# A change to a kernel

A Trainium2 kernel in raw Bass. Each change is traced through the code before it is run; then its result is given, and at the end why.

## The inputs

From the reference program:

~~~python
D_MODEL = 1024
BATCH = 1
SEQ = 256
DEPTH = 1
N_HEADS_DIL = 6
N_HEADS_MOBA = 6
N_HEADS_MEM = 4
N_HEADS_MIX = N_HEADS_DIL + N_HEADS_MOBA + N_HEADS_MEM
HEAD_DIM = D_MODEL // N_HEADS_MIX
W_DIL = N_HEADS_DIL * HEAD_DIM
W_MOBA = N_HEADS_MOBA * HEAD_DIM
W_MEM = N_HEADS_MEM * HEAD_DIM
MIX_WIDTH = W_DIL + W_MOBA + W_MEM
IN_WIDTH = 3 * W_DIL + 3 * W_MOBA + W_MEM
DIL_CONFIGS = ((128, 1), (512, 4), (2048, 16))
BAND_BLOCK = 128
MOBA_BLOCK = 256
MOBA_TOPK = 3
MOBA_QBLOCK = 128
MEM_LEN = 256
PEER_HEADS = 8
PEER_NKEYS = 128
PEER_EXPERTS = PEER_NKEYS * PEER_NKEYS
PEER_TOPK = 16
PEER_DKEY = 256
PEER_CHUNK = 128
RMS_EPS = 1e-6
NEG_INF = -1e30
DEPTH_2 = 2
RW_HEADS = 8
RW_HEAD = 64
RW_DIM = RW_HEADS * RW_HEAD
RW_LORA_W = 64
RW_LORA_A = 64
RW_LORA_G = 128
RW_SPLITS = [RW_DIM, 2 * RW_DIM, 3 * RW_DIM, 3 * RW_DIM + RW_LORA_W,
             3 * RW_DIM + RW_LORA_W + RW_LORA_A]
SG_GROUPS = 4
SG_CHUNK = 128
SG_GROUP_DIM = 128
AB_MIX_DIM = RW_DIM + SG_DIM
def setup_inputs(seed=0):
    out = dict(first_inputs(seed))
    for name, value in second_inputs(seed + 1).items():
        if name != "x":
            out[name + "_2"] = value
    return out
def setup_inputs(seed=0):
    import zlib
    import numpy as np
    out = dict(_drawn_inputs(seed))
    spreads = {}
    factors = {'qg_dil': 3.283,
     'kg_dil': 3.652,
     'qg_moba': 3.013,
     'kg_moba': 2.864,
     'qg_mem': 2.923,
     'kg_mem': 2.816,
     'og_dil': 2.992,
     'og_moba': 2.738,
     'og_mem': 3.03,
     'rw_w2_2': 5.317,
     'rw_a0_2': 3.235,
     'rw_k_k_2': 4.996,
     'rw_k_a_2': 4.716,
     'rw_gn_g_2': 8.0,
     'rw_gn_b_2': 8.0,
     'sg_ln_g_2': 8.0,
     'sg_ln_b_2': 8.0,
     'mla_q_norm_2': 8.0,
     'mla_kv_norm_2': 8.0,
     'moe_b_group_2': 4.831,
     'moe_b_expert_2': 8.0}
    for name, (base, spread) in spreads.items():
        noise = np.random.default_rng([zlib.crc32(name.encode()), seed]).standard_normal(out[name].shape)
        drawn = base * np.exp(spread * noise) if base else spread * noise
        out[name] = jnp.asarray(drawn.astype(out[name].dtype))
    for name, factor in factors.items():
        out[name] = (out[name] * factor).astype(out[name].dtype)
    return out
~~~

## The kernel

This version passes the check below. Parts that the changes do not touch are left out, as marked.

~~~python
from collections import deque
from contextlib import ExitStack, contextmanager
import math
import numpy as np
import concourse.bass as bass
from concourse import mybir
ALU = mybir.AluOpType
ACT = mybir.ActivationFunctionType
F32 = mybir.dt.float32
F32R = mybir.dt.float32r
U32 = mybir.dt.uint32
AX = mybir.AxisListType.X
P = 128
S = 256
NT = S // P
D = 1024
DC = D // P
MASKED = -1e32
HD = 64
H_DIL, H_MOBA, H_MEM = 6, 6, 4
H_MIX = H_DIL + H_MOBA + H_MEM
IN_W = 3 * HD * (H_DIL + H_MOBA) + HD * H_MEM
N_ALIBI = H_DIL + H_MOBA
SLOPES = [2.0 ** (-8.0 * (i + 1) / N_ALIBI) for i in range(N_ALIBI)]
PH, PK, TOPK = 8, 128, 16
RW_H, RW_N, CH = 8, 64, 64
NCH = S // CH
HP = RW_H // 2
NG2 = NCH * HP
SG = 4
MLA_H, MLA_NOPE, MLA_ROPE, MLA_V = 16, 64, 32, 64
MLA_QK = MLA_NOPE + MLA_ROPE
XA_H, XA_D = 4, 256
# ... lines 34 to 46 left out
def shape_constants():
    t = np.arange(S)
    dist = (t[:, None] - t[None, :]).astype(np.float32)
    causal = dist >= 0
# ... lines 51 to 57 stand in the diff
    c["window_keys"] = np.concatenate([row + W * np.arange(NE, dtype=np.float32)[None, :],
                                       row + LATE_KEY + W * np.arange(LATE, dtype=np.float32)[None, :]], 1)
# ... lines 60 to 69 stand in the diff
    pack = lambda m: m.reshape(NT, P, half).transpose(1, 0, 2).reshape(P, NT * half)
    c["cos"], c["sin"] = pack(np.cos(ang)), pack(np.sin(ang))
# ... lines 72 to 77 left out
    head = np.arange(HP)[None, :] * 2 + np.arange(P)[:, None] // RW_N
# ... lines 79 to 82 left out
    at, parts, n = {}, [], 0
    for k, v in c.items():
        v = np.ascontiguousarray(v, dtype=np.float32)
        at[k] = (n, v.shape[1])
        n += v.shape[1]
        parts.append(v)
# ... lines 89 to 96 stand in the diff
            ("gn_g", "rw_gn_g_2", P, HP), ("gn_b", "rw_gn_b_2", P, HP), ("sg_b", "sg_b_2", P, SG),
            ("q_norm", "mla_q_norm_2", P, 2), ("kv_norm", "mla_kv_norm_2", P, 2)]
def column_places():
    at, n = {}, 0
    for name, _, _, cols in vector_columns():
        at[name] = (n, cols)
# ... lines 103 to 106 left out
        self.sem = nc.alloc_semaphore(name=name)
        self.count = self.start = 0
    def up(self, n=1):
        self.count += n
        return self.sem
    def at(self, n):
        return self.start + n
    def repeated(self, times, each):
        self.count += (times - 1) * each
class WeightStream:
# ... lines 117 to 122 left out
        self.at, self.turn, self.places = {}, {}, {}
# ... lines 124 to 146 left out
    def load(self, sp):
        n = self.issued
        i, _ = self.next.popleft()
        self.next.append((i, n))
        self.at[n], self.places[n] = i, self.memory(i)
        self.used[i] += 1
        self.turn[n] = self.used[i]
        self.issued += 1
        src = self.sources[n]
        flat = self.slot(n)[:, 0:math.prod(src.shape[1:])]
        dst = (flat.rearrange("p (c n) -> p c n", n=src.shape[2]) if len(src.shape) == 3 else
               flat.rearrange("p (g m n) -> p g m n", g=src.shape[1], m=src.shape[2]))
        sp.dma_start(dst, src).then_inc(self.landed[i].up(16), 16)
    def wait_landed(self, pe, n):
        pe.wait_ge(self.landed[self.at[n]].sem, 16 * self.turn[n])
# ... lines 162 to 166 left out
    def prefetch(self, sp, end, first, freed):
        while self.ready(end):
            old = self.next[0][1]
            if old is not None and old >= first:
                sp.wait_ge(self.k.products.sem, self.k.products.at(freed[old]))
            self.load(sp)
class Kernel:
    def __init__(self, nc, dram, ctx):
        self.nc, self.dram, self.ctx, self.allocated = nc, dram, ctx, 0
        self.signals = []
        def signal(name):
            self.signals.append(Signal(nc, name))
            return self.signals[-1]
        self.products = signal("products")
        self.dve_evacuated = signal("dve_evacuated")
        self.act_evacuated = signal("act_evacuated")
        self.dve_step = signal("dve_step")
        self.act_step = signal("act_step")
        self.small_loaded = signal("small_loaded")
# ... lines 186 to 191 stand in the diff
        self.turned_copied = signal("turned_copied")
        self.heads_ready = signal("heads_ready")
        self.heads_scaled = signal("heads_scaled")
# ... lines 195 to 224 left out
        self.norms_rooted = signal("norms_rooted")
        self.norms_ready = signal("norms_ready")
        self.norms_applied = signal("norms_applied")
# ... lines 228 to 252 left out
        self.ps = ctx.enter_context(nc.psum_tensor("banks", [P, 8, 512], F32))
        self.streams = [WeightStream(self, n) for n in (FIRST_SLOTS, SLOTS)]
        self.stream = self.streams[0]
        self.const_at, _ = shape_constants()
        self.col_at, ncols = column_places()
        self.cols_sb = self.sb("columns", [P, ncols])
        self.ident = self.sb("identity", [P, P])[:, :]
# ... lines 260 to 263 left out
    def sb(self, name, shape, dt=F32, ctx=None):
        self.allocated += 1
        return (ctx or self.ctx).enter_context(self.nc.sbuf_tensor(f"{name}_{self.allocated}", shape, dt))
    @contextmanager
    def stage(self):
        with self.nc.Block() as block:
            yield block
        for s in self.signals:
            s.start = s.count
    def const(self, name, rows=P):
        a, n = self.const_at[name]
        return self.dram["consts"][0:rows, a:a + n]
    def col(self, name, i, rows=P):
        a, _ = self.col_at[name]
        return self.cols_sb[0:rows, a + i:a + i + 1]
    def cols(self, name, rows=P):
        a, n = self.col_at[name]
        return self.cols_sb[0:rows, a:a + n]
    def v(self, ins):
        ins.then_inc(self.dve_step.up(), 1)
        self.nc.vector.wait_ge(self.dve_step.sem, self.dve_step.count)
# ... lines 285 to 287 left out
def load_small(k, pairs, wait=True):
    with k.stage() as block:
        @block.sync
        def _(sp):
            if not k.stream.issued:
                if pairs and k.stream is k.streams[0]:
                    sp.wait_ge(k.small_loaded.sem, k.small_loaded.at(16 * len(pairs)))
                k.stream.prefetch(sp, 0, 0, {})
        @block.scalar
        def _(act):
            for dst, src in pairs:
                act.dma_start(dst, src).then_inc(k.small_loaded.up(16), 16)
            if wait:
                act.wait_ge(k.small_loaded.sem, k.small_loaded.at(16 * len(pairs)))
def run_products(k, units, tiles=(0, 0), beside=None):
# ... lines 303 to 305 left out
    for tile, _, who, copies in units:
# ... lines 307 to 315 left out
        def _(sp):
            k.stream.prefetch(sp, tiles[1], tiles[0], freed)
            if beside:
                beside[2](sp)
# ... lines 320 to 349 left out
def mm(k, out, lhsT, rhs, start=True, stop=True):
    return k.nc.tensor.matmul(out, lhsT, rhs, start=start, stop=stop)
def copy_out(k, out, rows, cols, scale=None, cols0=0, rows0=0):
    def go(eng, ps):
        src = ps[rows0:rows0 + rows, cols0:cols0 + cols]
# ... lines 355 to 362 left out
def token_products(k, xT, kc, tile, cols, c0, width, out, who=None, copy=None):
    units = []
    for tt in range(NT):
        def prod(ps, kk, tt=tt):
# ... lines 367 to 370 left out
        units.append((tile, [lambda ps, kk=kk, prod=prod: prod(ps, kk) for kk in range(kc)],
                      who or "va"[tt % 2], [cp]))
# ... lines 373 to 377 left out
def turn(k, src, n, outT, gain=None, pt=P, tiles=NT):
    units = []
    for c in range(n):
        trs = [lambda ps, c=c, tt=tt: k.nc.tensor.transpose(ps[:, tt * pt:(tt + 1) * pt],
# ... lines 382 to 386 left out
def row_rsqrt(k, jobs, eps):
    nc = k.nc
    with ExitStack() as c:
        sq = k.sb("squares", [P, 2048], ctx=c)
        with k.stage() as block:
# ... lines 392 to 403 left out
            def _(act):
                for n, (_, out) in enumerate(jobs):
                    act.wait_ge(k.dve_step.sem, k.dve_step.at(3 * (n + 1)))
                    nc.scalar.activation(out, out, ACT.Sqrt).then_inc(k.act_step.up(), 1)
def scale_groups(k, jobs):
    with k.stage() as block:
        @block.vector
        def _(dve):
            for rows, f in jobs:
                p, g, w = rows.shape
                k.nc.vector.tensor_tensor(rows, rows, f.unsqueeze(2).to_broadcast([p, g, w]),
                                          ALU.mult).then_inc(k.dve_step.up(), 1)
def layer_norm(k, x, gb, eps=1e-5):
    nc = k.nc
    with ExitStack() as c:
# ... lines 419 to 421 left out
        with k.stage() as block:
            @block.scalar
            def _(act):
                for tt in range(NT):
                    act.wait_ge(k.dve_step.sem, k.dve_step.at(4 * (tt + 1)))
                    nc.scalar.activation(rs[:, tt, :], rs[:, tt, :], ACT.Sqrt).then_inc(k.act_step.up(), 1)
            @block.vector
            def _(dve):
# ... lines 430 to 438 left out
                for tt in range(NT):
                    dve.wait_ge(k.act_step.sem, k.act_step.at(tt + 1))
# ... lines 441 to 542 stand in the diff
            return k.nc.vector.scalar_tensor_tensor(out=x[:, tt, c0:c0 + width], in0=x[:, tt, c0:c0 + width],
                                                    scalar=alpha, in1=ps[:, 0:width], op0=ALU.mult, op1=ALU.add)
        return go
    return at
def project_residual(k, xT, kc, first, x, alpha):
    units = []
    for j in range(2):
        units += token_products(k, xT, kc, first + j, 512, 0, 512, None, "v", residual(k, x, alpha, 512 * j, 512))
    run_products(k, units, (first, first + 2))
def first_block_attention(k, x, tiles):
    nc, sb = k.nc, k.sb
    with ExitStack() as c:
        proj = sb("projections", [P, NT, IN_W], ctx=c)
        kv = sb("memory_kv", [P, NT, 2 * HD * H_MEM], ctx=c)
        with ExitStack() as c2:
# ... lines 558 to 566 left out
            for src, dst, at, gain in ((x, xT, 0, "g_mix"), (mem, memT, NT, "g_memtok")):
                with k.stage() as block:
                    @block.vector
                    def _(dve):
                        for tt in range(NT):
                            nc.vector.tensor_scalar(y[:, tt, :], src[:, tt, :], f[:, at + tt:at + tt + 1], None,
                                                    ALU.mult).then_inc(k.dve_step.up(), 1)
                turn(k, y, DC, dst, lambda ch, gain=gain: k.col(gain, ch))
            units = []
            for j in range(IN_W // 512):
                units += token_products(k, xT, DC, tiles["w_in"] + j, 512, 0, 512,
# ... lines 578 to 589 stand in the diff
            for n, (src, c0, g) in enumerate(((proj, 0, 12), (proj, 3 * wd, 12), (proj, 6 * wd, 4), (kv, 0, 4))):
                g0 = (0, 12, 24, 28)[n]
                jobs.append((src[:, tt, c0:c0 + g * HD].rearrange("p (g w) -> p g w", g=g), gf[:, tt, g0:g0 + g]))
# ... lines 593 to 638 stand in the diff
             lambda a, b, t, i: v.max_index(i[:, 0:8], t[:, 0:8], a),
# ... lines 640 to 642 left out
    for step in steps:
        for item in lists:
            step(*item).then_inc(k.dve_step.up(), 1)
        v.wait_ge(k.dve_step.sem, k.dve_step.count)
def peer_routing(k, hT, tiles, slots_T):
    nc, sb = k.nc, k.sb
    with ExitStack() as c:
# ... lines 650 to 658 left out
        sc = sb("sub_scores", [P, 2, NT, PH, PK], ctx=c)
# ... lines 660 to 678 left out
        rows = sb("slot_rows", [P, NT, 3, PH * TOPK], ctx=c)
# ... lines 680 to 728 left out
        kv = [(sb("xa_k_T", [P, DC, S], ctx=c), sb("xa_v", [P, NT, D], ctx=c)) for _ in range(2)]
        load_small(k, [(memT[:, :, :], k.dram["mem_2_T"])])
        units = []
        for layer, (k_T, v_rows) in enumerate(kv):
# ... lines 733 to 752 left out
def peer_gates(k, slots_T, gates, raw):
    nc = k.nc
    GRP = 4
# ... lines 756 to 763 left out
            def _(sp):
                for key in range(2):
                    for which in range(2):
                        load_key(k, sp, raw, which, key, key)
# ... lines 768 to 809 left out
            def _(pe):
                for b in range(BUF):
                    outer(pe, b, b, False)
                with pe.Fori(1, turns) as i:
                    for b in range(BUF):
                        outer(pe, BUF * i + b, b, True)
                k.products.repeated(turns - 1, BUF)
# ... lines 817 to 830 left out
    src = k.dram[("peer_u_T", "peer_v_rows")[which]][bass.ds(key, 1)].rearrange("a p n -> p (a n)")
# ... lines 832 to 841 left out
            def _(act):
                nc.scalar.activation(hT_high[:, :, :], hT[:, :, :], ACT.Copy).then_inc(k.act_ready.up(), 1)
            @block.vector
            def _(dve):
                dve.wait_ge(k.act_ready.sem, k.act_ready.at(1))
                nc.vector.tensor_tensor(hT_low[:, :, :], hT[:, :, :], hT_high[:, :, :],
                                        ALU.subtract).then_inc(k.dve_step.up(), 1)
# ... lines 849 to 990 left out
    nc, sb = k.nc, k.sb
# ... lines 992 to 1002 left out
                def _(dve):
                    for tt in range(NT):
                        nc.vector.tensor_scalar(y[:, tt, :], x[:, tt, :], f[:, tt:tt + 1], None,
                                                ALU.mult).then_inc(k.dve_step.up(), 1)
# ... lines 1007 to 1022 left out
def store(k, pairs, wait=True):
    with k.stage() as block:
        @block.scalar
        def _(act):
            for dst, src in pairs:
                act.dma_start(dst, src).then_inc(k.rows_stored.up(16), 16)
            if wait:
                act.wait_ge(k.rows_stored.sem, k.rows_stored.at(16 * len(pairs)))
def rwkv_and_gating(k, tiles, hT, cat_T, scratch):
    nc, sb = k.nc, k.sb
# ... lines 1033 to 1045 left out
def rw_shape(k, shapes, name, rows=P):
    a = k.const_at[name][0] - k.const_at[RW_SHAPES[0]][0]
    return shapes[0:rows, a:a + k.const_at[name][1]]
def halves(half):
    return slice(half * 64, (half + 1) * 64)
def rwkv_front(k, tiles, hT, cat_T, scratch, AR, rows, decay_end, bonus_v, gates_T, gained_T, shapes, early, late):
    nc, sb = k.nc, k.sb
    VN, BN, KN = rows
    RATE = math.exp(-0.5)
    t0 = tiles["ab_in"]
    flat = lambda t: t.rearrange("p a b -> p (a b)")
# ... lines 1057 to 1078 left out
        squares = Kt[:, :, :].rearrange("p m (g n) -> p (m g) n", n=P)
        wide = lambda t: t.unsqueeze(2).to_broadcast([P, NT * SG, P])
# ... lines 1081 to 1092 left out
            def _(sp):
                k.stream.prefetch(sp, t0 + 6, t0, freed)
# ... lines 1095 to 1433 left out
    nc, sb = k.nc, k.sb
# ... lines 1435 to 1437 left out
        T, TT, X, Y, tmp = (sb(f"rw_{n}", [P, NG2, CH], ctx=c) for n in (
            "inverse", "inverse_T", "level_product", "Y_rows", "Y_scratch"))
# ... lines 1440 to 1443 left out
        eye = sb("rw_identity", [P, CH], ctx=c)
# ... lines 1445 to 1447 left out
        flat = lambda t: t.rearrange("p a b -> p (a b)")
# ... lines 1449 to 1514 left out
                def turned(ci):
                    pe.wait_ge(k.y_normed.sem, k.y_normed.at(ci + 1))
                    if ci:
                        pe.wait_ge(k.y_taken.sem, k.y_taken.at(ci))
                    heads(7, 0, lambda h, m: Y[h, ci * HP + m, :], lambda h, m: k.ident[h, h], True, True
                          ).then_inc(k.y_turned.up(), 1)
# ... lines 1521 to 1631 left out
def mla(k, x, hT, tiles, load_norm):
    nc, sb = k.nc, k.sb
    with ExitStack() as c:
        q_T = sb("mla_q_T", [MLA_QK, MLA_H, S], ctx=c)
        k_T = sb("mla_k_T", [MLA_QK, MLA_H, S], ctx=c)
        kv = sb("mla_kv", [P, NT, 2048], ctx=c)
        with ExitStack() as c2:
# ... lines 1639 to 1641 left out
            t0 = tiles["mla_in"]
# ... lines 1643 to 1645 left out
            jobs = [(p[:, tt, 256 * i:256 * (i + 1)].unsqueeze(1), f[:, tt, i:i + 1])
# ... lines 1647 to 1664 left out
            with k.stage() as block:
                @block.vector
                def _(dve):
                    v = nc.vector
                    for tt in range(NT):
# ... lines 1670 to 1682 left out
                        v.tensor_copy(kf[:, tt, :, MLA_NOPE:], ks.to_broadcast([P, MLA_H, MLA_ROPE])
                                      ).then_inc(k.dve_step.up(), 1)
                        v.tensor_copy(kf[:, tt, :, 0:MLA_NOPE], kv[:, tt, :].rearrange(
                            "p (h w) -> p h w", h=MLA_H)[:, :, 0:MLA_NOPE]).then_inc(k.dve_step.up(), 1)
            units = []
            for src, dst, who, s in ((q, q_T, "v", MLA_QK ** -0.5), (kf, k_T, "a", None)):
                for h in range(0, MLA_H, 2):
                    def piece(tt, hh, src=src):
                        if src is q:
                            return q[:, tt, hh * MLA_QK:(hh + 1) * MLA_QK]
                        return kf[:, tt, hh, :]
                    trs = [lambda ps, a=a, tt=tt, h=h, piece=piece: nc.tensor.transpose(
                        ps[0:MLA_QK, a * S + tt * P:a * S + (tt + 1) * P], piece(tt, h + a), k.ident)
                        for a in range(2) for tt in range(NT)]
# ... lines 1697 to 1711 stand in the diff
    t0 = tiles[f"xa{layer}"]
    with ExitStack() as c:
# ... lines 1714 to 1720 stand in the diff
            for m in range(4):
                u = feature_products(k, hT, DC, t0 + j, 512, m * P, P, [(q_T[:, 4 * j + m, :], 0, P)], "va"[m % 2])
# ... lines 1723 to 1734 stand in the diff
    first = tiles[f"moe{layer}"]
    with ExitStack() as c:
# ... lines 1737 to 1742 left out
        with ExitStack() as c2:
            NL = NG + NE
            w, bias, iota, ones = router
            lg = sb("router_logits", [P, NT, NL], ctx=c2)
            g8 = sb("group_logits", [P, NT, 8], ctx=c2)
            top = sb("router_top", [P, NT, 8], ctx=c2)
# ... lines 1749 to 1858 left out
                def _(pool):
                    nc.gpsimd.memset(rows_T[:, :, PAIRS:], 0.0).then_inc(k.act_step.up(), 1)
                    pool.wait_ge(k.act_step.sem, k.act_step.at(1))
# ... lines 1862 to 1943 left out
    for ch in range(DC):
# ... lines 1945 to 1949 left out
        last = k.nc.tensor.transpose(ps[:, m * P:(m + 1) * P], hidden_chunk(hid, m), k.ident)
# ... lines 1951 to 1958 left out
    for tt in range(NT):
# ... lines 1960 to 1982 left out
        def _(pool):
            for e in range(NE):
                at = pool.value_load(starts[0:1, e:e + 1], min_val=0, max_val=PAIRS)
                if e >= 2:
                    pool.wait_ge(k.up_products.sem, k.up_products.at(e - 1))
                nc.gpsimd.tensor_copy(b.window[:, e % 2, :, :],
                                      rows_T[:, :, bass.ds(at, W)]).then_inc(k.window_ready.up(), 1)
# ... lines 1990 to 2075 left out
    landed, rows_in, gate, up, silu_in, gated, turned, copied, down, evacuated, parted, shared, combined = (
        nc.alloc_semaphore(name=f"late_{n}_{layer}") for n in
        ("landed", "rows_in", "gate", "up", "silu_in", "gated", "turned", "copied", "down", "evacuated", "parted",
         "shared", "combined"))
# ... lines 2080 to 2159 left out
        def _(dve):
            for tt in range(NT):
                for half in range(2):
                    xs = x[:, tt, half * 512:(half + 1) * 512]
                    k.nc.vector.scalar_tensor_tensor(out=xs, in0=xs, scalar=alpha, in1=k.ps[:, 2 * tt + half, :],
                                                     op0=ALU.mult, op1=ALU.add).then_inc(k.dve_step.up(), 1)
def second_block(k, tiles, out):
    nc, sb = k.nc, k.sb
# ... lines 2168 to 2220 left out
        def columns(w, width=512):
# ... lines 2222 to 2226 left out
        st, tiles = k.stream, {}
        tiles["w_in"] = st.add(columns(wt("w_in")))
        tiles["w_mem_kv"] = st.add(columns(wt("w_mem_kv")))
        tiles["w_out"] = st.add(columns(wt("w_out")))
# ... lines 2231 to 2255 left out
def laid_out(inputs):
# ... lines 2257 to 2261 left out
    a["peer_v_rows"] = np.ascontiguousarray(np.asarray(inputs["peer_v"])[0].reshape(PK, PK, D).transpose(1, 0, 2))
    a["sg_ws_T"] = np.ascontiguousarray(np.asarray(inputs["sg_ws_2"])[0].transpose(2, 0, 1))
# ... lines 2264 to 2270 stand in the diff
    return a
def kernel(**inputs):
# ... lines 2273 to 2285 left out
~~~

## The check

Each version is built for the chip and then run in the instruction-level simulator with its race detector on. The run must end, and the outputs must be finite and agree with the reference within bounds. A version can fail by a data race, a semaphore race, a deadlock, NaN or inf, wrong values, a read of memory that it has not written, or a refusal by the build. The simulator fills memory that was never written with NaN and refuses most reads of bytes that still belong to an earlier tile.

## Change 1, to the kernel above

~~~diff
--- before.py
+++ after.py
@@ -51,7 +51,6 @@
     idist = dist.astype(np.int64)
     count = ((causal & (idist <= 128)).astype(np.float32) + (causal & (idist % 4 == 0))
              + (causal & (idist % 16 == 0))).astype(np.float32)
-    rows = lambda m: m.reshape(NT, P, S).transpose(1, 0, 2).reshape(P, NT * S)
     c = {}
     c["ident"] = np.eye(P, dtype=np.float32)
     row = (np.arange(P) % W).astype(np.float32)[:, None]
@@ -60,10 +59,15 @@
     c["iota"] = np.tile(np.arange(PAIRS + P, dtype=np.float32), (P, 1))
     c["ones"] = np.ones((P, P), np.float32)
     c["before"] = (np.arange(P)[:, None] < np.arange(P)[None, :]).astype(np.float32)
-    c["dist_moba"] = rows(np.where(causal, -dist, MASKED))
-    c["dist_dil"] = rows(np.where(count > 0, -dist, MASKED))
-    c["count"] = rows(count)
-    c["causal"] = rows(np.where(causal, 0.0, MASKED))
+    seen = lambda m: np.concatenate([m[0:P, 0:P], m[P:S, :]], 1)
+    c["dist_moba"] = seen(np.where(causal, -dist, MASKED))
+    c["dist_dil"] = seen(np.where(count > 0, -dist, MASKED))
+    c["log_count"] = seen(np.log(np.maximum(count, 1.0)))
+    group = np.arange(DC) // 3
+    of_group = (group[:, None] == np.arange(3)) / np.array([384.0, 384.0, 256.0])
+    c["group_of"] = np.tile(of_group.reshape(1, DC * 3), (P, 1))
+    c["group_rows"] = np.kron(np.eye(P, 3), np.ones((1, P)))
+    c["causal"] = seen(np.where(causal, 0.0, MASKED))
     half = MLA_ROPE // 2
     inv = 10000.0 ** (-np.arange(half, dtype=np.float32) / half)
     ang = (t[:, None].astype(np.float32) * inv[None, :]).astype(np.float32)
@@ -89,8 +93,8 @@
     return at, np.concatenate(parts, 1)
 def vector_columns():
     return [("g_mix", "g_mix", P, DC), ("g_memtok", "g_memtok", P, DC), ("g_ffn", "g_ffn", P, DC),
-            ("qg_dil", "qg_dil", HD, 1), ("kg_dil", "kg_dil", HD, 1), ("qg_moba", "qg_moba", HD, 1),
-            ("kg_moba", "kg_moba", HD, 1), ("qg_mem", "qg_mem", HD, 1), ("kg_mem", "kg_mem", HD, 1),
+            ("qg_dil", "qg_dil", P, 1), ("kg_dil", "kg_dil", P, 1), ("qg_moba", "qg_moba", P, 1),
+            ("kg_moba", "kg_moba", P, 1), ("qg_mem", "qg_mem", P, 1), ("kg_mem", "kg_mem", P, 1),
             ("og_dil", "og_dil", P, 3), ("og_moba", "og_moba", P, 3), ("og_mem", "og_mem", P, 2),
             ("mu", "ab_mu_2", P, 14), ("w0", "rw_w0_2", P, HP), ("a0", "rw_a0_2", P, HP),
             ("k_k", "rw_k_k_2", P, HP), ("k_a", "rw_k_a_2", P, HP), ("r_k", "rw_r_k_2", P, HP),
@@ -186,6 +190,10 @@
         self.scores_ready = signal("scores_ready")
         self.scores_read = signal("scores_read")
         self.shift_ready = signal("shift_ready")
+        self.diags_ready = signal("diags_ready")
+        self.heads_taken = signal("heads_taken")
+        self.biases_ready = signal("biases_ready")
+        self.group_squares = signal("group_squares")
         self.exps_ready = signal("exps_ready")
         self.probs_ready = signal("probs_ready")
         self.probs_turned = signal("probs_turned")
@@ -441,102 +449,139 @@
                     k.v(nc.vector.reciprocal(rs[:, tt, :], rs[:, tt, :]))
                     k.v(nc.vector.scalar_tensor_tensor(out=x[:, tt, :], in0=x[:, tt, :], scalar=rs[:, tt, :],
                                                        in1=gb[:, 1, :], op0=ALU.mult, op1=ALU.add))
-def attention(k, heads, dv):
+def attention(k, heads, pairs_out, beside=lambda pool, h: None):
     nc, H = k.nc, len(heads)
+    plain = [head[3][0] == "plain" for head in heads]
+    at0 = lambda h, tt: tt * (S if plain[h] else P)
+    width = lambda h, tt: S if plain[h] or tt else P
+    wide = len(heads[0][2](0)) > 1
+    SCORES, TURNS = 4, 4
     with ExitStack() as c:
-        sc = k.sb("scores", [P, 3, NT, S], ctx=c)
-        pT = k.sb("probs_T", [P, 2, 2, S], ctx=c)
+        sc = k.sb("scores", [P, SCORES, 2 * S], ctx=c)
+        pT = k.sb("probs_T", [P, TURNS, 2, S], ctx=c)
+        diag = k.sb("inverse_sums", [P, 2, NT, P], ctx=c)
         top = k.sb("row_max", [P, H, NT], ctx=c)
         den = k.sb("row_sum", [P, H, NT], ctx=c)
+        piece = lambda h, tt: sc[:, h % SCORES, at0(h, tt):at0(h, tt) + width(h, tt)]
+        score = lambda h, tt: k.ps[:, h % SCORES, at0(h, tt):at0(h, tt) + width(h, tt)]
         with k.stage() as block:
             @block.tensor
             def _(pe):
-                for i in range(H + 3):
-                    if i < H:
-                        q, kt, _, _, _ = heads[i]
-                        if i >= 2:
-                            pe.wait_ge(k.scores_read.sem, k.scores_read.at(i - 1))
-                        for tt in range(NT):
-                            for n in range(len(q)):
-                                last = mm(k, k.ps[:, i % 2, tt * S:(tt + 1) * S], q[n][:, tt * P:(tt + 1) * P],
-                                          kt[n], n == 0, n == len(q) - 1)
-                        last.then_inc(k.scores_ready.up(), 1)
-                    h = i - 2
-                    if 0 <= h < H:
-                        pe.wait_ge(k.probs_ready.sem, k.probs_ready.at(h + 1))
-                        if h >= 2:
-                            pe.wait_ge(k.turned_copied.sem, k.turned_copied.at(h - 1))
-                        for kt2 in range(2):
-                            for tt in range(NT):
-                                last = nc.tensor.transpose(k.ps[:, 2 + h % 2, kt2 * S + tt * P:kt2 * S + (tt + 1) * P],
-                                                           sc[:, h % 3, tt, kt2 * P:(kt2 + 1) * P], k.ident)
-                        last.then_inc(k.probs_turned.up(), 1)
-                    h = i - 3
-                    if 0 <= h < H:
-                        pe.wait_ge(k.turned_copied.sem, k.turned_copied.at(h + 1))
-                        if h >= 2:
-                            pe.wait_ge(k.heads_scaled.sem, k.heads_scaled.at(NT * (h - 1)))
-                        for tt in range(NT):
-                            for kt2 in range(2):
-                                last = mm(k, k.ps[:, 4 + h % 2, tt * 256:tt * 256 + dv],
-                                          pT[:, h % 2, kt2, tt * P:(tt + 1) * P], heads[h][2](kt2),
-                                          kt2 == 0, kt2 == 1)
-                        last.then_inc(k.heads_ready.up(), 1)
+                def scores(i):
+                    if i >= SCORES:
+                        pe.wait_ge(k.exps_ready.sem, k.exps_ready.at(NT * (i - SCORES + 2)))
+                    for tt in range(NT):
+                        for n in range(len(heads[i][0])):
+                            for h in (i, i + 1):
+                                q, kt = heads[h][0][n], heads[h][1][n]
+                                last = mm(k, score(h, tt), q[:, tt * P:(tt + 1) * P], kt[:, 0:width(h, tt)],
+                                          n == 0, n == len(heads[i][0]) - 1)
+                                if tt == NT - 1 and n == len(heads[i][0]) - 1:
+                                    last.then_inc(k.scores_ready.up(), 1)
+                def turned(h):
+                    pe.wait_ge(k.diags_ready.sem, k.diags_ready.at(h + 1))
+                    if h >= 2:
+                        pe.wait_ge(k.turned_copied.sem, k.turned_copied.at(h - 1))
+                    for tt in range(NT):
+                        for kt in range(width(h, tt) // P):
+                            last = mm(k, k.ps[:, 4 + h % 2, kt * S + tt * P:kt * S + (tt + 1) * P],
+                                      piece(h, tt)[:, kt * P:(kt + 1) * P], diag[:, h % 2, tt, :])
+                    last.then_inc(k.probs_turned.up(), 1)
+                def values(i):
+                    pe.wait_ge(k.turned_copied.sem, k.turned_copied.at(i + 2))
+                    if wide and i:
+                        pe.wait_ge(k.heads_taken.sem, k.heads_taken.at(i))
+                    elif i >= 4:
+                        pe.wait_ge(k.heads_taken.sem, k.heads_taken.at(i // 2 - 1))
+                    for kt in range(2):
+                        t0 = P if kt and not plain[i] else 0
+                        for h in (i, i + 1):
+                            for m, v in enumerate(heads[h][2](kt)):
+                                rows = slice(0, P) if wide else halves(h % 2)
+                                bank, at = (6 + h % 2, m * S) if wide else (6 + i // 2 % 2, 0)
+                                last = nc.tensor.matmul(k.ps[rows, bank, at + t0:at + S], v, pT[:, h % TURNS, kt, t0:S],
+                                                        start=kt == 0 and m == 0, stop=kt == 1, skip_group_check=True)
+                            if kt and (wide or h == i + 1):
+                                last.then_inc(k.heads_ready.up(), 1)
+                for i in range(H + 4):
+                    if i < H and i % 2 == 0:
+                        scores(i)
+                    if 0 <= i - 2 < H:
+                        turned(i - 2)
+                    if 0 <= i - 4 < H and i % 2 == 0:
+                        values(i - 4)
             @block.vector
             def _(dve):
-                for i in range(H + 3):
+                v = nc.vector
+                def shifted(h):
+                    kind, arg = heads[h][3]
+                    dve.wait_ge(k.scores_ready.sem, k.scores_ready.at(h + 1))
+                    if not plain[h]:
+                        if h >= SCORES:
+                            dve.wait_ge(k.probs_turned.sem, k.probs_turned.at(h - SCORES + 1))
+                        flat = sc[:, h % SCORES, 0:P + S]
+                        ps = k.ps[:, h % SCORES, 0:P + S]
+                        if kind == "alibi":
+                            slope, dist = arg
+                            k.v(v.scalar_tensor_tensor(out=flat, in0=dist, scalar=slope, in1=ps, op0=ALU.mult, op1=ALU.add))
+                        else:
+                            k.v(v.tensor_tensor(flat, arg, ps, ALU.add))
+                    for tt in range(NT):
+                        v.tensor_reduce(top[:, h, tt:tt + 1], (score if plain[h] else piece)(h, tt), AX, ALU.max,
+                                        negate=True).then_inc(k.shift_ready.up(), 1)
+                def inverted(h):
+                    dve.wait_ge(k.exps_ready.sem, k.exps_ready.at(NT * (h + 1)))
+                    v.reciprocal(den[:, h, :], den[:, h, :]).then_inc(k.probs_ready.up(), 1)
+                def copied(h):
+                    dve.wait_ge(k.probs_turned.sem, k.probs_turned.at(h + 1))
+                    if h >= TURNS:
+                        n = h - TURNS
+                        dve.wait_ge(k.heads_ready.sem, k.heads_ready.at(n + 1 if wide else n // 2 + 1))
+                    dst, src = pT[:, h % TURNS, :, :], k.ps[:, 4 + h % 2, :].rearrange("p (a b) -> p a b", a=2)
+                    if not plain[h]:
+                        v.tensor_copy(dst[:, 0, :], src[:, 0, :]).then_inc(k.dve_step.up(), 1)
+                        ins = v.tensor_copy(dst[:, 1, P:S], src[:, 1, P:S])
+                    else:
+                        ins = v.tensor_copy(dst, src)
+                    ins.then_inc(k.turned_copied.up(), 1)
+                for i in range(H + 2):
                     if i < H:
-                        kind, arg = heads[i][3]
-                        flat = sc[:, i % 3, :, :].rearrange("p a b -> p (a b)")
-                        dve.wait_ge(k.scores_ready.sem, k.scores_ready.at(i + 1))
-                        if i >= 3:
-                            dve.wait_ge(k.probs_turned.sem, k.probs_turned.at(i - 2))
-                        if kind == "alibi":
-                            slope, dist, _ = arg
-                            ins = nc.vector.scalar_tensor_tensor(out=flat, in0=dist, scalar=slope,
-                                                                 in1=k.ps[:, i % 2, :], op0=ALU.mult, op1=ALU.add)
-                        elif kind == "masked":
-                            ins = nc.vector.tensor_tensor(flat, arg, k.ps[:, i % 2, :], ALU.add)
-                        else:
-                            ins = nc.vector.tensor_copy(flat, k.ps[:, i % 2, :])
-                        ins.then_inc(k.scores_read.up(), 1)
-                        dve.wait_ge(k.scores_read.sem, k.scores_read.at(i + 1))
-                        k.v(nc.vector.tensor_reduce(top[:, i, :], sc[:, i % 3, :, :], AX, ALU.max))
-                        nc.vector.tensor_scalar(top[:, i, :], top[:, i, :], -1.0, None,
-                                                ALU.mult).then_inc(k.shift_ready.up(), 1)
-                    h = i - 1
-                    if 0 <= h < H:
-                        kind, arg = heads[h][3]
-                        dve.wait_ge(k.exps_ready.sem, k.exps_ready.at(NT * (h + 1)))
-                        if kind == "alibi" and arg[2] is not None:
-                            flat = sc[:, h % 3, :, :].rearrange("p a b -> p (a b)")
-                            k.v(nc.vector.tensor_tensor(flat, flat, arg[2], ALU.mult))
-                            k.v(nc.vector.tensor_reduce(den[:, h, :], sc[:, h % 3, :, :], AX, ALU.add))
-                        nc.vector.reciprocal(den[:, h, :], den[:, h, :]).then_inc(k.probs_ready.up(), 1)
-                    h = i - 3
-                    if 0 <= h < H:
-                        dve.wait_ge(k.probs_ready.sem, k.probs_ready.at(h + 1))
-                        dve.wait_ge(k.heads_ready.sem, k.heads_ready.at(h + 1))
-                        for tt in range(NT):
-                            nc.vector.tensor_scalar(heads[h][4](tt), k.ps[:, 4 + h % 2, tt * 256:tt * 256 + dv],
-                                                    den[:, h, tt:tt + 1], None,
-                                                    ALU.mult).then_inc(k.heads_scaled.up(), 1)
+                        shifted(i)
+                    if 0 <= i - 1 < H:
+                        inverted(i - 1)
+                    if 0 <= i - 2 < H:
+                        copied(i - 2)
+            @block.gpsimd
+            def _(pool):
+                for h in range(H):
+                    pool.wait_ge(k.probs_ready.sem, k.probs_ready.at(h + 1))
+                    if h >= 2:
+                        pool.wait_ge(k.probs_turned.sem, k.probs_turned.at(h - 1))
+                    for tt in range(NT):
+                        ins = nc.gpsimd.tensor_scalar(diag[:, h % 2, tt, :], k.ident, den[:, h, tt:tt + 1], None, ALU.mult)
+                    ins.then_inc(k.diags_ready.up(), 1)
+                    beside(pool, h)
             @block.scalar
             def _(act):
-                for i in range(H + 2):
+                def exps(h):
+                    if plain[h] and h >= SCORES:
+                        act.wait_ge(k.probs_turned.sem, k.probs_turned.at(h - SCORES + 1))
+                    for tt in range(NT):
+                        act.wait_ge(k.shift_ready.sem, k.shift_ready.at(NT * h + tt + 1))
+                        nc.scalar.activation(piece(h, tt), (score if plain[h] else piece)(h, tt), ACT.Exp,
+                                             bias=top[:, h, tt:tt + 1],
+                                             accum_out=den[:, h, tt:tt + 1]).then_inc(k.exps_ready.up(), 1)
+                def taken(i):
+                    for n in range(2 if wide else 1):
+                        act.wait_ge(k.heads_ready.sem, k.heads_ready.at(i + n + 1 if wide else i // 2 + 1))
+                        src = k.ps[:, 6 + n, :] if wide else k.ps[:, 6 + i // 2 % 2, 0:S]
+                        nc.scalar.activation(pairs_out(i + n if wide else i // 2), src,
+                                             ACT.Copy).then_inc(k.heads_taken.up(), 1)
+                for i in range(H + 5):
                     if i < H:
-                        act.wait_ge(k.shift_ready.sem, k.shift_ready.at(i + 1))
-                        for tt in range(NT):
-                            nc.scalar.activation(sc[:, i % 3, tt, :], sc[:, i % 3, tt, :], ACT.Exp,
-                                                 bias=top[:, i, tt:tt + 1],
-                                                 accum_out=den[:, i, tt:tt + 1]).then_inc(k.exps_ready.up(), 1)
-                    h = i - 2
-                    if h >= 0:
-                        act.wait_ge(k.probs_turned.sem, k.probs_turned.at(h + 1))
-                        if h >= 2:
-                            act.wait_ge(k.heads_ready.sem, k.heads_ready.at(h - 1))
-                        nc.scalar.activation(pT[:, h % 2, :, :].rearrange("p a b -> p (a b)"),
-                                             k.ps[:, 2 + h % 2, :], ACT.Copy).then_inc(k.turned_copied.up(), 1)
+                        exps(i)
+                    if 0 <= i - 5 < H and i % 2:
+                        taken(i - 5)
 def residual(k, x, alpha, c0, width):
     def at(tt):
         def go(eng, ps):
@@ -578,12 +623,17 @@
                                         lambda tt, j=j: proj[:, tt, 512 * j:512 * (j + 1)])
             units += token_products(k, memT, DC, tiles["w_mem_kv"], 512, 0, 512, lambda tt: kv[:, tt, :])
             run_products(k, units, (tiles["w_in"], tiles["w_mem_kv"] + 1))
-        q_T = sb("queries_T", [HD, H_MIX, S], ctx=c)
-        k_T = sb("keys_T", [HD, H_MIX, S], ctx=c)
-        out = sb("mixed_heads", [P, NT, D], ctx=c)
-        masks = sb("attention_constants", [P, 3, NT * S], ctx=c)
+        q_T = sb("queries_T", [P, H_MIX // 2, S], ctx=c)
+        k_T = sb("keys_T", [P, H_MIX // 2, S], ctx=c)
+        mixed = sb("mixed_T", [P, DC, S], ctx=c)
+        squares = sb("mixed_squares_T", [P, DC, S], ctx=c)
+        masks = sb("attention_constants", [P, 3, P + S], ctx=c)
+        biases = sb("dilated_biases", [P, H_DIL, P + S], ctx=c)
+        groups = sb("mixed_groups", [P, 3 * (DC + P)], ctx=c)
         gf = sb("group_factors", [P, NT, 40], ctx=c)
-        load_small(k, [(masks[:, n, :], k.const(name)) for n, name in enumerate(("dist_dil", "dist_moba", "count"))])
+        group_norm = sb("mixed_group_norms", [3, S], ctx=c)
+        load_small(k, [(masks[:, n, :], k.const(name)) for n, name in enumerate(("dist_dil", "dist_moba", "log_count"))]
+                   + [(groups[:, 0:3 * DC], k.const("group_of")), (groups[:, 3 * DC:], k.const("group_rows"))])
         wd = HD * H_DIL
         jobs = []
         for tt in range(NT):
@@ -593,46 +643,77 @@
         row_rsqrt(k, jobs, 1e-6)
         scale_groups(k, jobs)
         units = []
-        at = 0
-        for dst, h0, n, src, c0, gain in ((q_T, 0, 6, proj, 0, "qg_dil"), (k_T, 0, 6, proj, wd, "kg_dil"),
-                                          (q_T, 6, 6, proj, 3 * wd, "qg_moba"), (k_T, 6, 6, proj, 4 * wd, "kg_moba"),
-                                          (q_T, 12, 4, proj, 6 * wd, "qg_mem"), (k_T, 12, 4, kv, 0, "kg_mem")):
-            for h in range(0, n, 2):
-                trs = [lambda ps, a=a, tt=tt, src=src, c0=c0, h=h:
-                       nc.tensor.transpose(ps[0:HD, a * S + tt * P:a * S + (tt + 1) * P],
-                                           src[:, tt, c0 + (h + a) * HD:c0 + (h + a + 1) * HD], k.ident)
-                       for a in range(2) for tt in range(NT)]
-                def gained(eng, ps, dst=dst, h=h0 + h, gain=gain):
-                    o = dst[:, h:h + 2, :].rearrange("p a b -> p (a b)")
+        for dst, p0, n, src, c0, gain in ((q_T, 0, 3, proj, 0, "qg_dil"), (k_T, 0, 3, proj, wd, "kg_dil"),
+                                          (q_T, 3, 3, proj, 3 * wd, "qg_moba"), (k_T, 3, 3, proj, 4 * wd, "kg_moba"),
+                                          (q_T, 6, 2, proj, 6 * wd, "qg_mem"), (k_T, 6, 2, kv, 0, "kg_mem")):
+            for j in range(n):
+                trs = [lambda ps, tt=tt, src=src, c0=c0, j=j:
+                       nc.tensor.transpose(ps[:, tt * P:(tt + 1) * P], src[:, tt, c0 + j * P:c0 + (j + 1) * P], k.ident)
+                       for tt in range(NT)]
+                def gained(eng, ps, dst=dst, p=p0 + j, gain=gain):
                     if eng is nc.scalar:
-                        return eng.activation(o, ps[0:HD, :], ACT.Copy, scale=k.col(gain, 0, HD))
-                    return eng.tensor_scalar(o, ps[0:HD, :], k.col(gain, 0, HD),
-                                             HD ** -0.5 if dst is q_T else 1.0, ALU.mult, ALU.mult)
+                        return eng.activation(dst[:, p, :], ps[:, 0:S], ACT.Copy, scale=k.col(gain, 0))
+                    return eng.tensor_scalar(dst[:, p, :], ps[:, 0:S], k.col(gain, 0), HD ** -0.5, ALU.mult, ALU.mult)
                 units.append((None, trs, "v" if dst is q_T else "a", [gained]))
         run_products(k, units)
+        with k.stage() as block:
+            @block.gpsimd
+            def _(pool):
+                for h in range(H_DIL):
+                    nc.gpsimd.tensor_scalar(biases[:, h, :], masks[:, 0, :], SLOPES[2 * h], None,
+                                            ALU.mult).then_inc(k.biases_ready.up(), 1)
+                    pool.wait_ge(k.biases_ready.sem, k.biases_ready.at(2 * h + 1))
+                    nc.gpsimd.tensor_tensor(biases[:, h, :], biases[:, h, :], masks[:, 2, :],
+                                            ALU.add).then_inc(k.biases_ready.up(), 1)
         heads = []
         for h in range(H_MIX):
             if h < H_DIL:
-                v = lambda kt, h=h: proj[:, kt, 2 * wd + h * HD:2 * wd + (h + 1) * HD]
-                kind = ("alibi", (SLOPES[2 * h], masks[:, 0, :], masks[:, 2, :]))
+                v = lambda kt, h=h: [proj[:, kt, 2 * wd + h * HD:2 * wd + (h + 1) * HD]]
+                kind = ("masked", biases[:, h, :])
             elif h < H_DIL + H_MOBA:
                 g = h - H_DIL
-                v = lambda kt, g=g: proj[:, kt, 5 * wd + g * HD:5 * wd + (g + 1) * HD]
-                kind = ("alibi", (SLOPES[2 * g + 1], masks[:, 1, :], None))
+                v = lambda kt, g=g: [proj[:, kt, 5 * wd + g * HD:5 * wd + (g + 1) * HD]]
+                kind = ("alibi", (SLOPES[2 * g + 1], masks[:, 1, :]))
             else:
                 g = h - H_DIL - H_MOBA
-                v = lambda kt, g=g: kv[:, kt, (H_MEM + g) * HD:(H_MEM + g + 1) * HD]
+                v = lambda kt, g=g: [kv[:, kt, (H_MEM + g) * HD:(H_MEM + g + 1) * HD]]
                 kind = ("plain", None)
-            heads.append(([q_T[:, h, :]], [k_T[:, h, :]], v, kind,
-                          lambda tt, h=h: out[:, tt, h * HD:(h + 1) * HD]))
-        attention(k, heads, HD)
-        jobs = [(out[:, tt, c0:c0 + n].unsqueeze(1), gf[:, tt, i:i + 1])
-                for tt in range(NT) for i, (c0, n) in enumerate(((0, wd), (wd, wd), (2 * wd, D - 2 * wd)))]
-        row_rsqrt(k, jobs, 1e-6)
-        scale_groups(k, jobs)
-        outT = sb("mixed_T", [P, DC, S], ctx=c)
-        turn(k, out, DC, outT, lambda ch: k.col("og_dil", ch))
-        project_residual(k, outT, DC, tiles["w_out"], x, 1.0)
+            heads.append(([q_T[halves(h % 2), h // 2, :]], [k_T[halves(h % 2), h // 2, :]], v, kind))
+        def squared(pool, h):
+            if h >= 7 and h % 2 or h == H_MIX - 1:
+                for p in range((h - 7) // 2, H_MIX // 2 if h == H_MIX - 1 else (h - 5) // 2):
+                    pool.wait_ge(k.heads_taken.sem, k.heads_taken.at(p + 1))
+                    nc.gpsimd.tensor_tensor(squares[:, p, :], mixed[:, p, :], mixed[:, p, :],
+                                            ALU.mult).then_inc(k.group_squares.up(), 1)
+        attention(k, heads, lambda p: mixed[:, p, :], squared)
+        of_group = groups[:, 0:3 * DC].rearrange("p (c g) -> p c g", g=3)
+        rows_of = groups[0:3, 3 * DC:].rearrange("p (g n) -> p g n", g=3)
+        with k.stage() as block:
+            @block.tensor
+            def _(pe):
+                for ch in range(DC):
+                    last = mm(k, k.ps[0:3, 0, 0:S], of_group[:, ch, :], squares[:, ch, :], ch == 0, ch == DC - 1)
+                last.then_inc(k.products.up(), 1)
+                pe.wait_ge(k.norms_ready.sem, k.norms_ready.at(1))
+                for g in range(3):
+                    mm(k, k.ps[:, 1 + g, 0:S], rows_of[:, g, :], group_norm[:, :]).then_inc(k.products.up(), 1)
+            @block.vector
+            def _(dve):
+                v = nc.vector
+                dve.wait_ge(k.products.sem, k.products.at(1))
+                v.tensor_scalar(group_norm[:, :], k.ps[0:3, 0, 0:S], 1e-6, None, ALU.add).then_inc(k.shift_ready.up(), 1)
+                dve.wait_ge(k.norms_rooted.sem, k.norms_rooted.at(1))
+                v.reciprocal(group_norm[:, :], group_norm[:, :]).then_inc(k.norms_ready.up(), 1)
+                for ch in range(DC):
+                    dve.wait_ge(k.products.sem, k.products.at(2 + ch // 3))
+                    v.scalar_tensor_tensor(out=mixed[:, ch, :], in0=mixed[:, ch, :], scalar=k.col("og_dil", ch),
+                                           in1=k.ps[:, 1 + ch // 3, 0:S], op0=ALU.mult,
+                                           op1=ALU.mult).then_inc(k.norms_applied.up(), 1)
+            @block.scalar
+            def _(act):
+                act.wait_ge(k.shift_ready.sem, k.shift_ready.at(1))
+                nc.scalar.activation(group_norm[:, :], group_norm[:, :], ACT.Sqrt).then_inc(k.norms_rooted.up(), 1)
+        project_residual(k, mixed, DC, tiles["w_out"], x, 1.0)
 def top16(k, lists):
     v = k.nc.vector
     steps = [lambda a, b, t, i: v.max(t[:, 0:8], a),
@@ -1697,15 +1778,13 @@
                     units.append((None, trs, who, [copy_out(k, dst[:, h:h + 2, :].rearrange("p a b -> p (a b)"),
                                                             MLA_QK, 512, s)]))
             run_products(k, units)
-        out = sb("mla_out", [P, NT, D], ctx=c)
-        mask = sb("mla_causal", [P, NT * S], ctx=c)
+        outT = sb("mla_out_T", [P, DC, S], ctx=c)
+        mask = sb("mla_causal", [P, P + S], ctx=c)
         load_small(k, [(mask[:, :], k.const("causal"))])
         attention(k, [([q_T[:, h, :]], [k_T[:, h, :]],
-                       lambda kt, h=h: kv[:, kt, h * 128 + MLA_NOPE:(h + 1) * 128], ("masked", mask[:, :]),
-                       lambda tt, h=h: out[:, tt, h * MLA_V:(h + 1) * MLA_V]) for h in range(MLA_H)], MLA_V)
-        outT = sb("mla_out_T", [P, DC, S], ctx=c)
+                       lambda kt, h=h: [kv[:, kt, h * 128 + MLA_NOPE:(h + 1) * 128]], ("masked", mask[:, :]))
+                      for h in range(MLA_H)], lambda p: outT[:, p, :])
         load_norm()
-        turn(k, out, DC, outT)
         project_residual(k, outT, DC, t0 + 4, x, ALPHA)
 def cross_attention(k, x, hT, layer, tiles, load_norm):
     nc, sb = k.nc, k.sb
@@ -1714,7 +1793,6 @@
         q_T = sb("xa_q_T", [P, DC, S], ctx=c)
         k_T = sb("xa_k_T", [P, DC, S], ctx=c)
         v = sb("xa_v", [P, NT, D], ctx=c)
-        out = sb("xa_out", [P, NT, D], ctx=c)
         load_small(k, [(k_T[:, :, :], k.dram["xa_k_T"][layer]), (v[:, :, :], k.dram["xa_v"][layer])], wait=False)
         units = []
         for j in range(2):
@@ -1723,12 +1801,12 @@
                 units.append(u[:3] + ([copy_out(k, q_T[:, 4 * j + m, :], P, S, XA_D ** -0.5)],))
         run_products(k, units, (t0, t0 + 2))
         load_small(k, [])
+        outT = sb("xa_out_T", [P, DC, S], ctx=c)
         attention(k, [([q_T[:, 2 * h, :], q_T[:, 2 * h + 1, :]], [k_T[:, 2 * h, :], k_T[:, 2 * h + 1, :]],
-                       lambda kt, h=h: v[:, kt, h * XA_D:(h + 1) * XA_D], ("plain", None),
-                       lambda tt, h=h: out[:, tt, h * XA_D:(h + 1) * XA_D]) for h in range(XA_H)], XA_D)
-        outT = sb("xa_out_T", [P, DC, S], ctx=c)
+                       lambda kt, h=h: [v[:, kt, h * XA_D + m * P:h * XA_D + (m + 1) * P] for m in range(2)],
+                       ("plain", None)) for h in range(XA_H)],
+                  lambda h: outT[:, 2 * h:2 * h + 2, :].rearrange("p a b -> p (a b)"))
         load_norm()
-        turn(k, out, DC, outT)
         project_residual(k, outT, DC, t0 + 2, x, ALPHA)
 def moe(k, x, hT, layer, tiles, router, load_norm, spare):
     nc, sb = k.nc, k.sb
@@ -2264,7 +2342,7 @@
     a["mem_2_T"] = np.ascontiguousarray(np.asarray(inputs["mem_2"])[0].T.reshape(DC, P, S).transpose(1, 0, 2))
     cols = []
     for name, src, rows, n in vector_columns():
-        m = np.asarray(inputs[src]).reshape(n, rows).T
+        m = np.resize(np.asarray(inputs[src]), (n, rows)).T
         cols.append(np.concatenate([m, np.zeros((P - rows, n), m.dtype)], 0))
     a["columns"] = np.ascontiguousarray(np.concatenate(cols, 1))
     a["consts"] = shape_constants()[1]
~~~

### Trace

1. Hunks in order.
 - Constants: `rows` goes; `seen` packs each mask into 384 columns; `log_count`, `group_of`, `group_rows` are new and `count` is dropped.
 - Columns: six head gains become P rows, filled by `np.resize`.
 - Signals: `diags_ready`, `heads_taken`, `biases_ready`, `group_squares`.
 - `attention`: scores in banks 0-3, turned in 4-5, values in 6-7; `sc` and `pT` have four slots, `diag` two; Pool builds the diagonals.
 - First block: `q_T`/`k_T` hold head pairs, plus `biases`, `squares`, `mixed` and a group-norm stage.
 - `mla`, cross attention: outputs arrive transposed and `turn` goes.
 - `laid_out`: resize.

2. Constants. `seen` gives [128, 128+256] = 384, equal to `P + S`. Its first 128 columns are rows 0-127 against keys 0-127; the dropped quarter is wholly causal-masked. `of_group` is [8,3], rows 0-2, 3-5 and 6-7, divided by 384, 384 and 256, giving 24 columns. `group_rows` is [128,384]. `groups` has 3*(8+128) = 408 = 24+384 columns. A count of zero gives log(1)=0 beside -1e32 times a slope, so exp is 0. A count c gives c·exp(s), the old product. Whether left-out lines still use `rows` or `count` cannot be seen.

3. Columns. A gain of 64 values resized to (1,128) repeats it, so partitions 64-127 get the odd head's gain. Unchanged entries keep n*rows values. `k.col("og_dil", ch)` for ch 0..7 crosses 3+3+2 adjacent columns. The queries go to "v" with `HD ** -0.5`, the keys to "a" without it, so the unconditional scale touches only queries.

4. Scores. For i=0 and i=2 there is no wait and banks 0-3 are fresh. At i=4 PE waits `exps_ready` 2*(4-4+2)=4, heads 0 and 1, whose banks 0 and 1 are reused. At i=14 it waits 24, heads 0-11; banks 2 and 3 held heads 10 and 11. Each head's second exp follows its head's DVE reads, so DVE has also left the bank. Do two row tiles meet in a bank? Head i uses partitions 0-63 and bank i%4, head i+1 uses 64-127 and (i+1)%4; parity keeps them apart. Cross attention runs n=0 for both heads, then n=1. Each tt region finishes its sum before tt=1 sets start and clears the bits, so nothing is lost.

5. `sc` slots. Head 4 overwrites slot 0. The masked path waits `probs_turned.at(1)`, the plain path waits the same on ACT. Head 12, plain, waits at(9), head 8 turned. In-place exp of piece tt=0 can overlap the DVE reduction of tt=1, at columns 0-127 and 128-383: disjoint. `k.v` completes `flat` before the reduction reads it. `negate=True` replaces the old multiply by -1.

6. Plain heads: may DVE and ACT read one bank together? DVE issues `tensor_reduce` on `score(h, 0)`, then `score(h, 1)`. ACT waits only `shift_ready.at(NT * h + tt + 1)`, so for head 12 at 25 it reads columns 0-255 of bank 0 while DVE may read 256-511 of it. Nothing orders the pair. The Trainium skill's PSUM page states that ScalarE and VectorE reads of one bank and quadrant collide on the chip, reads against reads included. As memory accesses both are reads and no value depends on their order. Whether the simulator's detector counts two reads as a bank conflict is not shown; this stays open and is the largest risk.

7. Diagonals. Pool waits `probs_ready` h+1, and from h=2 `probs_turned.at(h-1)`, head h-2, which used diag slot h%2. Only the tt=1 instruction increments. Could tt=0 be unfinished? Each Q7 core handles instruction N before N+1, and completion needs all eight cores, as the skill's GPSIMD page describes; the tt=1 increment therefore covers tt=0. The operands are SBUF only. `piece.T @ diag` scales column q by that query's inverse sum: correct.

8. Turned. Head 2 reuses bank 4 after `turned_copied.at(1)`. A masked head writes kt=0 columns 0-255 and kt=1 columns 384-511. `copied` reads just those, and `values` reads kt=1 from `t0 = P`. No unwritten byte is read; a plain head writes all 512. `pT` slot 0 for head 4 waits `heads_ready.at(1)`, pair 0. For head 15, n=11, it waits 6, the pair 10-11.

9. Values. Narrow: heads use partitions 0-63 and 64-127 of one bank, different column tiles, which the skill allows together. Start clears only the quadrants written. For masked heads kt=1 adds to columns 128-255; columns 0-127 need only kt=0. Pair 2 (i=4) waits `heads_taken.at(1)`, freeing bank 6. Wide: m=0 of kt=0 clears the bank, m=1 without start overwrites cleared bits, and kt=1 adds. At i=2 it waits `heads_taken.at(2)`, so both banks are free. `skip_group_check=True` marks the unusual groups; how the builder treats that flag is not shown.

10. Deadlock? PE i=4: scores(4) needs exps 0-1; turned(2) needs inverted(2), DVE trip 3; values(0) needs copied(1), DVE trip 3, which needs turned(1), PE trip 3. DVE trip 6: copied(4) needs values(0), PE trip 4. ACT takes pair 0 at trip 5, and values(4) at PE trip 8 wants it. Tail at H=16: values(14) at PE trip 18, copied(15) at DVE trip 17, taken(14) at ACT trip 19, inside range(21). Wide: values(2) at PE trip 6 needs taken(0) at ACT trip 5. No cycle.

11. Pool's `squared`. h=7 takes p=0, h=9 p=1, h=11 p=2, h=13 p=3, h=15 p=4..7, all eight chunks. The last waits `heads_taken` 8 after the final diagonals are issued, so no engine waits behind it for a diagonal. Chunk p was written by ACT before its count p+1.

12. Biases. For h=0 the product gives 1 and is waited at 1; for h=5 at 11. The addition follows, and the stage ends before attention.

13. Group norm. PE sums eight chunks into bank 0 [3,256] and increments to 1; DVE adds eps, ACT roots, DVE inverts, each through a wait. PE writes banks 1-3 with products 2, 3, 4; DVE waits `2 + ch // 3`, i.e. 2 for ch 0 and 4 for ch 7. The multiply has one PSUM tensor input, which is legal.

14. Other callers. MLA's value slice is 64 wide, so heads 2p and 2p+1 fill chunk p. Cross attention places m at column 256m, matching `outT[:, 2*h:2*h+2]`. Attention scratch grows from 10 KiB of scores and probabilities to 18 KiB, against smaller query and key tiles in the first block; the SBUF total cannot be formed.

15. Weighing. Bank reuse, semaphore counts, written regions and arithmetic close. The riskiest new access is the ACT read of `score(h, 0)` beside the DVE read of `score(h, 1)`; no line orders it, though both only read, and `exps_ready` orders both before PE's next write. If the detector counts paired reads, a bank conflict would be the first failure. Lacking a conflicting write, the forecast is a pass with that reservation.

Verdict before the run: it passes the check (chance of passing: 62 in 100).

### Result

The version failed with a data race.

~~~text
PsumBankConflict: PSUM bank conflict (core 0): Activation READ(banks) and the earlier DVE READ(banks) both use PSUM bank 0, partitions 0-31, and nothing orders them: the earlier instruction is DVE instruction #143 and engine Activation is only synchronized with DVE instructions through #142.
Prior Instruction I-1000 : DVE TensorReduce out=[dt.float32@row_max_26_set+25:[[32, 128], [1, 1]]] in=[dt.float32@banks_set+256:[[4096, 128], [1, 256]]] op=AluOpType.max axis=AxisListType.X negate=True  update:S[shift_ready]++1
Current Instruction I-1180 : ACT Activation wait:S[shift_ready]>=25 out=[dt.float32@scores_23_set:[[2048, 128], [1, 256]], dt.float32@row_sum_27_set+24:[[32, 128], [1, 1]]] in=[dt.float32@banks_set:[[4096, 128], [1, 256]], dt.float32@row_max_26_set+24:[[32, 128], [1, 1]], 1, 0] func=ActivationFunctionType.Exp  update:S[exps_ready]++1
~~~

## Trying a fix

Step 6 found this. `TensorReduce` on `banks_set+256` is `score(12, 1)`, DVE #143; the `Activation` on `banks_set` waits only for `shift_ready>=25`, hence synchronization through #142. Plain heads must wait for both reductions, 26 here; masked heads exponentiate SBUF pieces and keep their wait.

~~~diff
--- before.py
+++ after.py
@@ -568,5 +568,6 @@
                         act.wait_ge(k.probs_turned.sem, k.probs_turned.at(h - SCORES + 1))
                     for tt in range(NT):
-                        act.wait_ge(k.shift_ready.sem, k.shift_ready.at(NT * h + tt + 1))
+                        seen = NT * (h + 1) if plain[h] else NT * h + tt + 1
+                        act.wait_ge(k.shift_ready.sem, k.shift_ready.at(seen))
                         nc.scalar.activation(piece(h, tt), (score if plain[h] else piece)(h, tt), ACT.Exp,
                                              bias=top[:, h, tt:tt + 1],
~~~

Count 26 orders both reads of head 12's bank before its first exponential; heads 13 to 15 and cross attention follow the same rule. DVE issues both reductions without waiting for ACT between them, so no cycle appears, and its next head uses another bank. No memory is added. The remaining risk is a later fault this early stop hid, in the group norm, MLA or cross attention, whose printed orders and counts appear to close. Chance of passing: 82 in 100.

The patched version passed the check.

The run confirms that ordering both reductions before either exponential ends the race; the patched version was not run on a chip. The patch cures the fault: masked heads keep their early wait, and plain heads give up only the overlap of the first exponential with the second reduction, which was itself the conflict. Cross attention, whose heads are all plain, is mended by the same line. No other place to mend shows in the printed code.

## Why change 1 failed

The deciding rule is the one step 6 cites from the Trainium skill's PSUM page: two engines may not use one bank and quadrant at once, reads against reads included. In the original kernel, `nc.vector.tensor_copy(flat, k.ps[:, i % 2, :])` moved plain scores to SBUF, so ACT's exponential read `sc`, after both maxima.

A chip can be harmed as well (not run): the page measured such reads, where they overlap in time, raising `PSUM_COLLISION`.

The trace in hindsight. Step 6 found the pair, bank, columns and count, and cited the rule, then reasoned "As memory accesses both are reads and no value depends on their order." Both are reads, but the second half does not hold on a chip: by the same page, reads of one bank and quadrant collide even at disjoint columns, colliding readers mostly get wrong data, and the run completes with status 1004. The check as stated does not name bank conflicts; the result shows that the race detector counts two engines' unordered reads of one bank and quadrant as a data race. With the page's rule already cited, the unordered pair should have been forecast as a failure.

Step 15 repeats the error with "Lacking a conflicting write, the forecast is a pass with that reservation." No write is needed: the missing order, which the step itself states, was enough.

The deciding counts of steps 10, 11 and 14 hold on recounting: the tail at ACT trip 19, `heads_taken` reaching 8, and the attention scratch growing from 10 KiB to 18 KiB. The patched version's pass brought no second fault to light.

To carry over. When a change lets two of TensorE, ScalarE and VectorE access the same PSUM bank and quadrant, require an order between the two accesses, such as a wait that covers the earlier one, even if both only read and the columns are disjoint.
